# A change to a kernel

A Trainium2 kernel in raw Bass. Each change is traced through the code before it is run; then its result is given, and at the end why.

## The inputs

From the reference program:

~~~python
D_MODEL = 1024
BATCH = 1
SEQ = 1024
DEPTH = 2
CONV_CH = 512
CONV_W = 3
MLA_HEADS = 8
QK_NOPE = 64
QK_ROPE = 32
V_DIM = 64
Q_RANK = 384
KV_RANK = 256
ROPE_THETA = 10000.0
ATTN_BLOCK = 128
EVEN_SPLITS = (CONV_CH, 2 * CONV_CH, 3 * CONV_CH, 3 * CONV_CH + Q_RANK, 3 * CONV_CH + Q_RANK + KV_RANK)
EVEN_IN = 3 * CONV_CH + Q_RANK + KV_RANK + QK_ROPE
EVEN_MIX = CONV_CH + MLA_HEADS * V_DIM
SG_WIDTH = 1024
SG_GROUPS = 8
SG_CHUNK = 128
N_GROUPS = 4
EXP_PER_GROUP = 8
N_EXPERTS = N_GROUPS * EXP_PER_GROUP
TOP_K = 2
D_EXPERT = 512
MOE_BLOCK = 128
PLE_DIM = 256
N_EVEN = (DEPTH + 1) // 2
N_ODD = DEPTH // 2
NORM_EPS = 1e-6
NEG_INF = -1e30
kernel_name = "hybrid_conv_mla_sgmlp_hmoe"
~~~

The reference program's inputs, by name, type and shape:

~~~text
x: float32 [1, 1024, 1024]
p: float32 [2, 1, 1024, 256]
positions: int32 [1, 1024]
norm_mix: float32 [2, 1024]
norm_ffn: float32 [2, 1024]
w_in_e: float32 [1, 1024, 2208]
conv_w: float32 [1, 3, 512]
q_norm: float32 [1, 384]
w_q_up: float32 [1, 384, 768]
kv_norm: float32 [1, 256]
w_kv_up: float32 [1, 256, 1024]
w_out_e: float32 [1, 1024, 1024]
w_in_o: float32 [1, 1024, 2048]
v_norm: float32 [1, 1024]
w_s: float32 [1, 8, 128, 128]
b_s: float32 [1, 8, 128]
w_out_o: float32 [1, 1024, 1024]
w_router_group: float32 [2, 1024, 4]
w_router_expert: float32 [2, 1024, 32]
w_gate: float32 [2, 32, 1024, 512]
w_up: float32 [2, 32, 1024, 512]
w_down: float32 [2, 32, 512, 1024]
norm_ple: float32 [2, 1024]
w_ple_gate: float32 [2, 1024, 1024]
w_ple_proj: float32 [2, 256, 1024]
final_norm: float32 [1024]
~~~

## The kernel

This version passes the check below. Parts that the changes do not touch are left out, as marked.

~~~python
from contextlib import ExitStack
import numpy as np
import concourse.bass as bass
from concourse import mybir
F32 = mybir.dt.float32
F32R = mybir.dt.float32r
I32 = mybir.dt.int32
BF16 = mybir.dt.bfloat16
ALU = mybir.AluOpType
ACT = mybir.ActivationFunctionType
AXX = mybir.AxisListType.X
P = 128
D = 1024
T = 1024
NT = T // P
KD = D // P
# ... lines 17 to 21 left out
H, NOPE, ROPE, VD = 8, 64, 32, 64
DQK = NOPE + ROPE
# ... lines 24 to 26 left out
UNIT = 2048
RING = 6
SPLIT = 4
# ... lines 30 to 38 left out
class Tally:
    def __init__(self, sem):
        self.sem, self.base, self.k = sem, 0, 0
    def inc(self, ins, n=1):
# ... lines 43 to 55 left out
class Count:
    def __init__(self, sem, base):
        self.sem, self.base = sem, base
    def __call__(self, n):
        return self.sem, n + self.base
def program(nc, A, out):
    with ExitStack() as ctx:
# ... lines 63 to 68 left out
        def count(name, total):
            c, at = counts.get(name) or (sem(name), 0)
            counts[name] = c, at + total
            return Count(c, at)
# ... lines 73 to 81 stand in the diff
        causal = keep("causal", [P, P])
        ones_b = keep("ones_b", [P, P], BF16)
# ... lines 84 to 86 left out
        ss = keep("ss", [P, NT])
        rstd = keep("rstd", [P, NT])
# ... lines 89 to 93 left out
        gain = keep("gain", [P, D])
        fence = keep("fence", [P, 10])
        ARENA = top[0]
# ... lines 97 to 102 stand in the diff
                assert self.at <= SBUF_END, (name, self.at - SBUF_END)
                return t
        banks = ctx.enter_context(nc.psum_tensor("banks", [P, 8 * 512], F32))
        def bank(b, n=1):
            return banks[:, b * 512:(b + n) * 512]
# ... lines 108 to 115 left out
        ring_full = [sem(f"ring_full{i}") for i in range(RING)]
        unit_pe = sem("unit_pe")
        unit_dve = sem("unit_dve")
        class Stream:
            def __init__(self):
                self.owner = []
                self.n_pe = self.n_dve = 0
            def dense(self, n):
                first = len(self.owner)
                for _ in range(n):
                    self.n_pe += 1
                    self.owner.append((unit_pe, self.n_pe))
                return first
            def expert(self, n):
                first = len(self.owner)
# ... lines 131 to 134 left out
            def wait_free(self, sp, u):
                if u >= RING:
                    sp.wait_ge(*self.owner[u - RING])
        stream = Stream()
        def full(eng, u):
            eng.wait_ge(ring_full[u % RING], 16 * (u // RING + 1))
        def load_unit(sp, u, src, n, parts=P):
            stream.wait_free(sp, u)
# ... lines 143 to 149 stand in the diff
                self.s_g = count("norm_gain", 16)
                self.s_ss = count("norm_squares", NT)
                self.s_mean = count("norm_mean", 2)
                self.s_root = count("norm_root", 2)
                self.s_xn = count("norm_xn", NT)
                self.s_tr = count("norm_tr", 2 * NT)
                self.s_evA = count("norm_evA", NT)
                self.s_evD = count("norm_evD", NT)
                self.s_st = [count(f"norm_store{i}", 16 * NT // self.nbuf) for i in range(self.nbuf)] \
                    if store is not None else None
                self.done = [self.s_evA(NT), self.s_evD(NT)]
            def sp(self, sp):
                if self.prior:
                    sp.wait_ge(*self.prior.s_xn(NT))
                sp.dma_start(gain[:], self.gain_row.partition_broadcast(P)).then_inc(self.s_g.sem, 16)
            def sp_store(self, sp):
                for t in range(NT):
                    sp.wait_ge(*self.s_xn(t + 1))
                    sp.dma_start(self.store[t * P:(t + 1) * P, :], self.xn[:, t % self.nbuf, :])\
                      .then_inc(self.s_st[t % self.nbuf].sem, 16)
            def act(self, act, last=None):
                def square(t):
# ... lines 172 to 188 stand in the diff
                    if t >= 1:
                        square(t - 1)
# ... lines 191 to 200 stand in the diff
                    dve.tensor_scalar(rstd[:, 4 * n:4 * n + 4], ss[:, 4 * n:4 * n + 4], 1.0 / D, EPS,
                                      ALU.mult, ALU.add).then_inc(self.s_mean.sem, 1)
# ... lines 203 to 221 stand in the diff
                mean(0)
                last(5)
                invert(0)
                dve.wait_ge(*self.s_g(16))
# ... lines 226 to 228 left out
                last(7)
                scale(2)
                mean(1)
# ... lines 232 to 283 stand in the diff
                  .then_inc(s_x[n], 16)
            sp.dma_start(cols[:], A["cols"]).then_inc(s_load, 16)
        def setup_pool(pool):
            pool.memset(ident[:], 0.0).then_inc(pool_chain.sem, 1)
# ... lines 288 to 304 left out
        yt0 = a0("yt", [P, KD, T])
# ... lines 306 to 313 left out
        pt = xt0[:, 4:6, :]
# ... lines 315 to 319 left out
        REG = slice(64, 96)
# ... lines 321 to 331 left out
        s_wh = [sem("s_wh0"), sem("s_wh1")]
# ... lines 333 to 346 left out
        s_yte = sem("s_yte")
        def in_sp(sp):
            sp.dma_start(posi[REG, :], A["positions"].partition_broadcast(32)).then_inc(s_pos, 16)
            for n, (u, w) in enumerate(zip(in_units, IN_W)):
                src = A["w_in_kv"] if n == 1 else A["w_in_e"][4 if n == 0 else n - 2]
# ... lines 352 to 376 left out
        WQ = 3 * DQK
        def head_product(pe, dst, m, hf, b):
            rank, nk, first, step, w = ((cq, 3, 0, DQK, DQK), (ckv, 2, WQ, NOPE, NOPE))[m]
# ... lines 380 to 421 left out
        def in_act(act):
            for g, group in enumerate(GROUPS):
# ... lines 424 to 427 left out
                src = bank(g % 8)
                if group[0] == "in":
# ... lines 430 to 433 left out
                    elif n == 1:
                        dst, src = (ckv[:, b, sl], src) if b < 2 else (rt[REG, 0, sl], src[REG, :])
# ... lines 436 to 586 left out
        def att_pe(pe):
            ahead(pe, s_ptr, s_pv)
            def scores(i, n, last=False):
# ... lines 590 to 597 left out
                for c in range(0, (b + 1) * P, 512):
                    w = min(512, (b + 1) * P - c)
                    dst = bank(2 * (n % 2), 2)[:, c:c + w]
                    last = c + w == (b + 1) * P
# ... lines 602 to 642 left out
        def pt_out(eng, write, parity, s_done, i, n):
            for nn, j0, cnt, g in PT_GROUPS:
                if nn == n and g % 2 == parity:
                    eng.wait_ge(s_ptr, GT * i + (g + 2))
                    eng.wait_ge(s_pv, STEPS * i + (max(n - 1, 0) + 1))
                    write(pt[:, n % 2, j0 * P:(j0 + cnt) * P], bank(4 + g % 2)[:, 0:cnt * P]).then_inc(s_done, 1)
        def att_act(act):
            ahead(act, s_qkv, s_exp, s_pta)
            def exps(i, n):
# ... lines 652 to 656 left out
                act.activation(prob[:, n % 2, 0:w], bank(2 * (n % 2), 2)[:, 0:w], ACT.Exp,
                               bias=lrow[:, 2 * NT + b:2 * NT + b + 1],
                               accum_out=lrow[:, u * NT + b:u * NT + b + 1]).then_inc(s_exp, 1)
            def turn(i, last):
                for n in range(STEPS):
                    u, b = n // NT, n % NT
# ... lines 663 to 668 stand in the diff
            exps(0, 0)
            turns(act, turn)
        def att_dve(dve):
# ... lines 672 to 685 left out
            def turn(i, last):
                for n in range(STEPS):
                    u, b = n // NT, n % NT
# ... lines 689 to 694 stand in the diff
                        rope_step(dve, 1 - u, b - 3)
# ... lines 696 to 704 left out
        def yt_pe(pe):
            pe.wait_ge(s_o, 1 + H * NT)
            for t in range(NT):
                if t >= 2:
                    pe.wait_ge(s_yte, t - 1)
# ... lines 710 to 712 left out
        def yt_act(act):
            for t in range(NT):
                act.wait_ge(s_yt, t + 1)
# ... lines 716 to 738 stand in the diff
                tag = self.tag = f"m{l}_"
                a = Arena(tag)
                self.hi = a("hi", [P, SPLIT, UNIT], F32R)
# ... lines 742 to 748 left out
                self.y = a("y", [P, 2, D])
                self.xf = a("xf", [P, D])
                self.hf = a("hf", [P, F])
# ... lines 752 to 757 stand in the diff
                self.oh = b("oh", [P, 2, NT, E])
# ... lines 759 to 771 left out
                self.q_s = b("q_s", [P, 2 * NT, P], BF16)
# ... lines 773 to 781 stand in the diff
                def S(n, total):
                    return count("moe_" + n, total)
# ... lines 784 to 795 left out
                self.s_of, self.s_ow, self.s_oi, self.s_ox, self.s_op, self.s_oa, self.s_od, self.s_oy = (
                    Count(sem(f"beyond{l}_{n}"), 0)
# ... lines 798 to 802 left out
            def tile(self, t):
                return self.s_comb(2 * t + 2)
# ... lines 805 to 857 left out
            def route_dve(self, dve):
# ... lines 859 to 887 left out
                for k in range(2):
                    m, first, oh = sm[:, 2 + k, :], sm[:, 8 + k, :], self.oh[:, k]
# ... lines 890 to 985 left out
            def full(self, eng, e, r, what, half):
                u, ur = self.unit(e, what, half), self.unit(r, what, half)
                g0, gr = self.first, self.first + self.unit(r, what, half)
                turns = gr // RING + 1
                if isinstance(e, int):
                    eng.wait_ge(ring_full[gr % RING], 16 * turns)
                else:
                    eng.wait_ge(ring_full[gr % RING], (e - r) * 16 + 16 * turns)
# ... lines 994 to 999 left out
            def sp(self, sp):
                self.over_loop(sp, lambda e, r: [self.load(sp, x, rx, w, hf)
                                                 for (x, w), (rx, _) in zip(self.steps(e), self.steps(r))
                                                 for hf in range(2)])
# ... lines 1004 to 1090 left out
            def act(self, act):
                def x_hi(e, r):
                    act.wait_ge(*self.s_xtr(e + 1))
                    if not isinstance(e, int) or e >= 2:
                        act.wait_ge(*self.s_use(self.used(e - 2, "u")))
                    act.activation(self.xh[:, r % 2, :], bank(0, 2), ACT.Copy).then_inc(self.s_xh.sem, 1)
# ... lines 1097 to 1130 left out
            def dve(self, dve):
                def x_lo(e, r):
                    dve.wait_ge(*self.s_xh(e + 1))
                    dve.tensor_tensor(self.xl[:, r % 2, :], bank(0, 2), self.xh[:, r % 2, :].bitcast(F32),
                                      ALU.subtract).then_inc(self.s_xl.sem, 1)
# ... lines 1136 to 1170 left out
            def pool(self, pool):
                def gather(e):
                    self.gather(pool, idx_x[:, e:e + 1], self.xg[:, e % 2, :]).then_inc(self.s_gx[e % 2].sem, 16)
                def store(e):
# ... lines 1175 to 1195 left out
            def beyond_sp(self, sp):
                sp.wait_ge(unit_dve, stream.owner[self.first + 6 * E - 1][1])
                n = self.number(sp)
                with sp.If(n > 0):
                    with sp.Fori(0, n) as j:
                        sp.wait_ge(*self.s_of(j + 1))
                        e = sp.value_load(ov_e[0:1, bass.ds(j, 1)], min_val=0, max_val=E - 1)
                        for m, (w, q) in enumerate((("w_gate", KD), ("w_up", KD), ("w_down", F // P))):
                            src = A[w][self.l].rearrange("e (p q) n -> e p (q n)", q=q)[bass.ds(e, 1)]
# ... lines 1205 to 1269 left out
            def beyond_dve(self, dve):
                n = self.number(dve)
                with dve.If(n > 0):
                    with dve.Fori(0, n) as j:
                        dve.wait_ge(*self.s_oa(4 * j + 2))
                        dve.tensor_tensor(self.hm[:], self.sg[:], bank(3), ALU.mult).then_inc(self.s_od.sem, 1)
            def combine_pool(self, pool, rows):
                both = y_dram.rearrange("(k t p) d -> t p k d", k=2, p=P)
                for t in range(NT):
                    if t >= ROWS:
                        pool.wait_ge(*self.s_comb(2 * (t - ROWS + 1)))
                    pool.dma_start(rows[:, t % ROWS, :, :], both[t]).then_inc(self.s_row[t % ROWS].sem, 16)
            def combine_dve(self, dve, rows, t):
                dve.wait_ge(*self.s_row[t % ROWS](16 * (t // ROWS + 1)))
                for k in range(2):
                    if k:
                        dve.wait_ge(*self.s_comb(2 * t + 1))
                    dve.scalar_tensor_tensor(h[:, t, :], rows[:, t % ROWS, k, :],
                                             w_tok[:, k * NT + t:k * NT + t + 1], h[:, t, :],
                                             ALU.mult, ALU.add).then_inc(self.s_comb.sem, 1)
        class Ple:
# ... lines 1291 to 1320 stand in the diff
                for g in range(2 * NT):
                    t, c = divmod(g, 2)
                    if g < 2:
                        full(pe, self.proj_units + c)
# ... lines 1325 to 1331 stand in the diff
                pe.wait_ge(*self.s_pr(2 * NT))
                pe.nop().then_inc(unit_pe, 2)
            def act_proj(self, act, t):
# ... lines 1335 to 1375 stand in the diff
                self.xt = a("xt", [P, KD, T])
                self.ut = a("ut", [P, KD, T])
                self.v = a("v", [P, NT, SG])
                self.ws = a("ws", [P, SGG, P])
                self.bs = a("bs", [P, SGG, P])
                self.tmp = a("tmp", [P, 2, 512])
                self.norm = NormTranspose(A["norm_mix"][1:2, :], self.xt, self.v[:, 0:4, :], ready)
                self.units = [stream.dense(2) for _ in range(4)]
                self.s_ws, self.s_bs, self.s_mask, self.s_u, self.s_ue, self.s_v, self.s_ve, self.s_sq, self.s_r, self.s_vs, self.s_s, self.s_t, self.s_y = (
                    Count(sem("gmlp_" + n), 0) for n in ("ws", "bs", "mask", "u", "ue", "v", "ve", "sq", "r", "vs", "s", "t", "y"))
            def sp(self, sp):
                for c, u in enumerate(self.units):
# ... lines 1388 to 1394 stand in the diff
            def pool(self, pool):
                pool.wait_ge(*self.s_ws(16))
                pool.affine_select(out=self.ws[:], in_=self.ws[:], compare_op=ALU.is_ge, fill=0.0, base=0,
                                   pattern=[[0, SGG], [1, P]], channel_multiplier=-1).then_inc(self.s_mask.sem, 1)
            def pe(self, pe):
# ... lines 1400 to 1437 left out
                for g in range(SGG):
                    for hf in range(2):
# ... lines 1440 to 1446 left out
                        ins.then_inc(self.s_s.sem, 1)
            def act(self, act):
                for g in range(16):
                    b, hf = divmod(g, 2)
                    act.wait_ge(*self.s_u(g + 1))
                    act.activation(self.ut[:, b, hf * 512:(hf + 1) * 512], bank(4 + g % 4),
                                   ACT.Gelu_apprx_tanh).then_inc(self.s_ue.sem, 1)
                for n in range(16):
                    c, t = divmod(n, NT)
                    act.wait_ge(*self.s_v(n + 1))
                    act.activation(self.v[:, t, c * 512:(c + 1) * 512], bank(n % 4),
                                   ACT.Gelu_apprx_tanh).then_inc(self.s_ve.sem, 1)
                act.wait_ge(*self.s_ve(16))
                for t in range(NT):
                    act.activation(self.xt[:, t, :], self.v[:, t, :], ACT.Square,
# ... lines 1462 to 1467 stand in the diff
                dve.wait_ge(*self.s_r(2))
                dve_chain.link(dve, dve.reciprocal(rstd[:], rstd[:]))
# ... lines 1470 to 1474 left out
                for n in range(16):
# ... lines 1476 to 1478 left out
                    dve.wait_ge(*self.s_s(n + 1))
                    dve.scalar_tensor_tensor(tmp.rearrange("p (t c) -> p t c", c=P),
                                             bank(4 + n % 4).rearrange("p (t c) -> p t c", c=P),
                                             cols[:, C_VN + g:C_VN + g + 1],
                                             self.bs[:, g, :].unsqueeze(1).to_broadcast([P, 4, P]),
# ... lines 1484 to 1489 stand in the diff
                self.s_g, self.s_ss, self.s_mean, self.s_root, self.s_o, self.s_out = (
                    Count(sem("final_" + n), 0) for n in ("gain", "squares", "mean", "root", "o", "out"))
            def sp(self, sp):
                sp.wait_ge(*self.prior.s_xn(NT))
                sp.dma_start(gain[:], A["final_norm"].partition_broadcast(P)).then_inc(self.s_g.sem, 16)
                for t in range(NT):
                    sp.wait_ge(*self.s_o(t + 1))
                    sp.dma_start(out[t * P:(t + 1) * P, :], h[:, t, :]).then_inc(self.s_out.sem, 16)
                sp.wait_ge(*self.s_out(16 * NT))
            def act(self, act, last):
                def square(t):
# ... lines 1501 to 1507 stand in the diff
                    act.activation(rstd[:, 4 * n:4 * n + 4], rstd[:, 4 * n:4 * n + 4], ACT.Sqrt)\
                       .then_inc(self.s_root.sem, 1)
# ... lines 1510 to 1517 left out
            def dve(self, dve, last):
                def mean(n):
                    dve.wait_ge(*self.s_ss(4 * n + 4))
                    dve.tensor_scalar(rstd[:, 4 * n:4 * n + 4], ss[:, 4 * n:4 * n + 4], 1.0 / D, EPS,
                                      ALU.mult, ALU.add).then_inc(self.s_mean.sem, 1)
                def scale(n):
                    dve.wait_ge(*self.s_root(n // 4 + 1))
                    if n % 4 == 0:
                        dve_chain.link(dve, dve.reciprocal(rstd[:, n:n + 4], rstd[:, n:n + 4]))
                    dve.scalar_tensor_tensor(h[:, n, :], h[:, n, :], rstd[:, n:n + 1], gain[:],
                                             ALU.mult, ALU.mult).then_inc(self.s_o.sem, 1)
# ... lines 1529 to 1532 left out
                dve.wait_ge(*self.s_g(16))
# ... lines 1534 to 1540 left out
                for t in range(4, NT):
                    scale(t)
# ... lines 1543 to 1549 stand in the diff
        block = ctx.enter_context(nc.Block())
        @block.sync
        def _(sp):
            setup_sp(sp)
# ... lines 1554 to 1560 stand in the diff
                moe.norm.sp_store(sp)
                ple.norm.sp(sp)
                moe.sp(sp)
                moe.beyond_sp(sp)
                ple.sp(sp)
# ... lines 1566 to 1574 stand in the diff
            setup_pool(pool)
            for moe, ple in ((moe0, ple0), (moe1, ple1)):
                moe.iotas(pool)
# ... lines 1578 to 1583 left out
        def _(act):
            norm0.act(act)
            in_act(act)
# ... lines 1587 to 1626 stand in the diff
                pe.wait_ge(s, v)
# ... lines 1628 to 1633 left out
            for moe, ple in ((moe0, ple0), (moe1, ple1)):
                moe.norm.pe(pe)
                moe.route_pe(pe)
# ... lines 1637 to 1643 stand in the diff
                    gate1.pe(pe)
                    out1.pe(pe)
def _panels(w, width):
# ... lines 1647 to 1653 left out
    half = ROPE // 2
# ... lines 1655 to 1691 left out
~~~

## The check

Each version is built for the chip and then run in the instruction-level simulator with its race detector on. The run must end, and the outputs must be finite and agree with the reference within bounds. A version can fail by a data race, a semaphore race, a deadlock, NaN or inf, wrong values, a read of memory that it has not written, or a refusal by the build. The simulator fills memory that was never written with NaN and refuses most reads of bytes that still belong to an earlier tile.

## Change 1, to the kernel above

~~~diff
--- before.py
+++ after.py
@@ -73,9 +73,10 @@
         top = [(nc.sbuf_base + 63) // 64 * 64]
         def keep(name, shape, dt=F32):
             t = nc.alloc_sbuf_tensor_at(name, shape, dt, offset=top[0])
-            top[0] += (int(np.prod(shape[1:])) * 4 + 31) // 32 * 32
+            top[0] += (int(np.prod(shape[1:])) * (2 if dt is BF16 else 4) + 31) // 32 * 32
             return t
         h = keep("h", [P, NT, D])
+        ring_lo = nc.alloc_sbuf_tensor_at("ring_lo", [P, RING, UNIT], F32R, offset=top[0])
         ring = keep("ring", [P, RING, UNIT])
         ident = keep("ident", [P, P])
         ones = keep("ones", [P, P])
@@ -97,6 +98,9 @@
         class Arena:
             def __init__(self, tag):
                 self.tag, self.at = tag, ARENA
+            def go(self, kib):
+                self.at = ARENA + kib * 1024
+                return self
             def __call__(self, name, shape, dt=F32):
                 t = nc.alloc_sbuf_tensor_at(f"{self.tag}_{name}", shape, dt, offset=self.at)
                 self.at += (int(np.prod(shape[1:])) * 4 + 31) // 32 * 32
@@ -143,7 +147,8 @@
             sp.dma_start(ring[:, u % RING, 0:n], src).then_inc(ring_full[u % RING], 16)
         class NormTranspose:
             prior = None
-            def __init__(self, gain_row, xt, xn, ready, store=None):
+            def __init__(self, gain_row, xt, xn, ready, store=None, product=None):
+                self.product = product
                 self.gain_row, self.xt, self.xn, self.ready, self.store = gain_row, xt, xn, ready, store
                 self.prior, NormTranspose.prior = NormTranspose.prior, self
                 self.nbuf = xn.shape[1]
@@ -172,17 +177,12 @@
                     act.wait_ge(*self.ready(t))
                     if t:
                         act.wait_ge(*self.s_ss(t))
-                    act.activation(bank(2, 2), h[:, t, :], ACT.Square, accum_out=ss[:, t:t + 1])\
+                    act.activation(bank(6, 2), h[:, t, :], ACT.Square, accum_out=ss[:, t:t + 1])\
                        .then_inc(self.s_ss.sem, 1)
                 def root(n):
                     act.wait_ge(*self.s_mean(n + 1))
                     act.activation(rstd[:, 4 * n:4 * n + 4], rstd[:, 4 * n:4 * n + 4], ACT.Sqrt)\
                        .then_inc(self.s_root.sem, 1)
-                def out(t):
-                    act.wait_ge(*self.s_tr(2 * t + 1))
-                    act.activation(self.xt[:, 0:4, t * P:(t + 1) * P],
-                                   bank(2 * (t % 2)).rearrange("p (k c) -> p k c", c=P),
-                                   ACT.Copy).then_inc(self.s_evA.sem, 1)
                 for t in range(NT):
                     if last:
                         last(t)
@@ -191,10 +191,35 @@
                     if t == 5:
                         root(0)
                 square(NT - 1)
-                out(0)
+                self.out_act(act, 0)
                 root(1)
-                for t in range(1, NT):
-                    out(t)
+                for t in range(1, 2 if self.product else NT):
+                    self.out_act(act, t)
+            def out_act(self, act, t):
+                if self.product:
+                    act.wait_ge(*self.s_tr(2 * t + 2))
+                    self.product.x_hi(act, t, bank(2 * (t % 2), 2))
+                else:
+                    act.wait_ge(*self.s_tr(2 * t + 1))
+                    act.activation(self.xt[:, 0:4, t * P:(t + 1) * P],
+                                   bank(2 * (t % 2)).rearrange("p (k c) -> p k c", c=P),
+                                   ACT.Copy).then_inc(self.s_evA.sem, 1)
+            def out_dve(self, dve, t):
+                if self.product:
+                    self.product.x_lo(dve, t, bank(2 * (t % 2), 2))
+                else:
+                    dve.wait_ge(*self.s_tr(2 * t + 2))
+                    dve.tensor_copy(self.xt[:, 4:8, t * P:(t + 1) * P],
+                                    bank(2 * (t % 2) + 1).rearrange("p (k c) -> p k c", c=P))\
+                       .then_inc(self.s_evD.sem, 1)
+            def scale(self, dve, t):
+                b = t % self.nbuf
+                if t >= self.nbuf:
+                    dve.wait_ge(*self.s_tr(2 * (t - self.nbuf + 1)))
+                    if self.s_st:
+                        dve.wait_ge(*self.s_st[b](16 * (t // self.nbuf)))
+                dve.scalar_tensor_tensor(self.xn[:, b, :], h[:, t, :], rstd[:, t:t + 1], gain[:],
+                                         ALU.mult, ALU.mult).then_inc(self.s_xn.sem, 1)
             def dve(self, dve, last=None):
                 def mean(n):
                     dve.wait_ge(*self.s_ss(4 * n + 4))
@@ -203,19 +228,7 @@
                 def invert(n):
                     dve.wait_ge(*self.s_root(n + 1))
                     dve_chain.link(dve, dve.reciprocal(rstd[:, 4 * n:4 * n + 4], rstd[:, 4 * n:4 * n + 4]))
-                def scale(t):
-                    b = t % self.nbuf
-                    if t >= self.nbuf:
-                        dve.wait_ge(*self.s_tr(2 * (t - self.nbuf + 1)))
-                        if self.s_st:
-                            dve.wait_ge(*self.s_st[b](16 * (t // self.nbuf)))
-                    dve.scalar_tensor_tensor(self.xn[:, b, :], h[:, t, :], rstd[:, t:t + 1], gain[:],
-                                             ALU.mult, ALU.mult).then_inc(self.s_xn.sem, 1)
-                def out(t):
-                    dve.wait_ge(*self.s_tr(2 * t + 2))
-                    dve.tensor_copy(self.xt[:, 4:8, t * P:(t + 1) * P],
-                                    bank(2 * (t % 2) + 1).rearrange("p (k c) -> p k c", c=P))\
-                       .then_inc(self.s_evD.sem, 1)
+                scale, out = (lambda t: self.scale(dve, t)), (lambda t: self.out_dve(dve, t))
                 last = last or (lambda t: None)
                 for t in range(5):
                     last(t)
@@ -232,52 +245,78 @@
                 out(0)
                 scale(3)
                 invert(1)
-                for t in range(1, NT):
+                for t in range(1, 2 if self.product else NT):
                     out(t)
                     if t + 3 < NT:
                         scale(t + 3)
+            def tile_dve(self, dve, t):
+                if t + 2 < NT:
+                    self.out_dve(dve, t + 2)
+                if t + 5 < NT:
+                    self.scale(dve, t + 5)
+            def transposes(self, pe, t):
+                pe.wait_ge(*self.s_xn(t + 1))
+                for half in range(2):
+                    if t >= 2:
+                        pe.wait_ge(*(self.product.s_xl if self.product else (self.s_evA, self.s_evD)[half])(t - 1))
+                    for k in range(4):
+                        ins = pe.transpose(bank(2 * (t % 2) + half)[:, k * P:(k + 1) * P],
+                                           self.xn[:, t % self.nbuf, (4 * half + k) * P:(4 * half + k + 1) * P],
+                                           ident[:])
+                    ins.then_inc(self.s_tr.sem, 1)
             def pe(self, pe):
                 for t in range(NT):
-                    pe.wait_ge(*self.s_xn(t + 1))
-                    if t == 1:
-                        pe.wait_ge(*self.s_ss(NT))
-                    for half in range(2):
-                        if t >= 2:
-                            pe.wait_ge(*(self.s_evA, self.s_evD)[half](t - 1))
-                        for k in range(4):
-                            ins = pe.transpose(bank(2 * (t % 2) + half)[:, k * P:(k + 1) * P],
-                                               self.xn[:, t % self.nbuf, (4 * half + k) * P:(4 * half + k + 1) * P],
-                                               ident[:])
-                        ins.then_inc(self.s_tr.sem, 1)
-        class TokenMajor:
-            def __init__(self, tag, xt, panels, kd, width, first_bank=4, nbanks=4):
-                self.xt, self.panels, self.kd, self.width = xt, panels, kd, width
-                self.units = [stream.dense(2) for _ in panels]
-                self.b0, self.nb = first_bank, nbanks
-                self.n = len(panels) * NT
-                self.s_mm = count("out_mm", self.n)
-                self.s_take = count("out_take", self.n)
+                    self.transposes(pe, t)
+        class TileProduct:
+            def __init__(self, panels, hi, xh, xl, taken):
+                self.panels, self.hi, self.xh, self.xl, self.taken = panels, hi, xh, xl, taken
+                self.first = stream.dense(4)
+                self.s_wh, self.s_wl = count("dense_w_hi", 4), count("dense_w_lo", 4)
+                self.s_xh, self.s_xl = count("dense_x_hi", NT), count("dense_x_lo", NT)
+                self.s_mm = count("dense_mm", 2 * NT)
             def sp(self, sp):
-                for u, src in zip(self.units, self.panels):
-                    for half in range(2):
-                        load_unit(sp, u + half, src[:, half * UNIT:(half + 1) * UNIT], UNIT)
-            def pe(self, pe, ready):
-                for s, v in ready:
-                    pe.wait_ge(s, v)
-                for c, u in enumerate(self.units):
-                    for t in range(NT):
-                        g = c * NT + t
-                        if g >= self.nb:
-                            pe.wait_ge(*self.s_take(g - self.nb + 1))
-                        for k in range(self.kd):
-                            if t == 0 and k % 4 == 0:
-                                full(pe, u + k // 4)
-                            w = ring[:, (u + k // 4) % RING, (k % 4) * 512:(k % 4 + 1) * 512]
-                            ins = pe.matmul(bank(self.b0 + g % self.nb), self.xt[:, k, t * P:(t + 1) * P], w,
-                                            start=(k == 0), stop=(k == self.kd - 1))
-                        ins.then_inc(self.s_mm.sem, 1)
-            def bank_of(self, g):
-                return bank(self.b0 + g % self.nb)
+                for n in range(4):
+                    load_unit(sp, self.first + n, self.panels[n // 2][:, n % 2 * UNIT:(n % 2 + 1) * UNIT], UNIT)
+            def slot(self, n):
+                return (self.first + n) % RING
+            def w_hi(self, act, n):
+                full(act, self.first + n)
+                act.activation(self.hi[n], ring[:, self.slot(n), :], ACT.Copy).then_inc(self.s_wh.sem, 1)
+            def w_lo(self, dve, n):
+                dve.wait_ge(*self.s_wh(n + 1))
+                dve.tensor_tensor(ring_lo[:, self.slot(n), :], ring[:, self.slot(n), :], self.hi[n].bitcast(F32),
+                                  ALU.subtract).then_inc(self.s_wl.sem, 1)
+            def x_hi(self, act, t, src):
+                if t >= 2:
+                    act.wait_ge(*self.s_mm(2 * (t - 1)))
+                act.activation(self.as_(self.xh, t, src), src, ACT.Copy).then_inc(self.s_xh.sem, 1)
+            def x_lo(self, dve, t, src):
+                dve.wait_ge(*self.s_xh(t + 1))
+                dve.tensor_tensor(self.as_(self.xl, t, src), src, self.as_(self.xh, t, src).bitcast(F32),
+                                  ALU.subtract).then_inc(self.s_xl.sem, 1)
+            def as_(self, x, t, src):
+                b = x[:, t % 2, :]
+                return b.rearrange("p (k c) -> p k c", c=P) if len(src.shape) == 3 else b
+            def pe(self, pe, t):
+                pe.wait_ge(*self.s_xl(t + 1))
+                for c in range(2):
+                    if t >= 1:
+                        pe.wait_ge(*self.taken(2 * t + c - 1))
+                    for k in range(KD):
+                        n = 2 * c + k // 4
+                        if t == 0 and k % 4 == 0:
+                            pe.wait_ge(*self.s_wl(n + 1))
+                        xs = slice(k * P, (k + 1) * P)
+                        ws = slice(k % 4 * 512, (k % 4 + 1) * 512)
+                        x_hi, x_lo = self.xh[:, t % 2, xs], self.xl[:, t % 2, xs]
+                        w_hi, w_lo = self.hi[n][:, ws], ring_lo[:, self.slot(n), ws]
+                        pe.matmul(bank(4 + c), x_hi, w_hi, start=(k == 0), stop=False)
+                        pe.matmul(bank(4 + c), x_hi, w_lo, start=False, stop=False)
+                        ins = pe.matmul(bank(4 + c), x_lo, w_hi, start=False, stop=(k == KD - 1))
+                    ins.then_inc(self.s_mm.sem, 1)
+                if t == NT - 1:
+                    pe.wait_ge(*self.s_mm(2 * NT))
+                    pe.nop().then_inc(unit_pe, 4)
         def setup_sp(sp):
             for n in range(4):
                 sp.dma_start(h[:, 2 * n:2 * n + 2, :], A["x"].rearrange("(t p) d -> p t d", p=P)[:, 2 * n:2 * n + 2, :])\
@@ -663,6 +702,8 @@
                     if not (last and n + 1 == STEPS):
                         exps(i, n + 1)
                     pt_out(act, lambda o, x: act.activation(o, x, ACT.Copy), 0, s_pta, i, n)
+                    if last and n in SPLIT_STEPS:
+                        out0.g.w_hi(act, SPLIT_STEPS.index(n))
                     if b < 4 and not (last and u == 1):
                         act.wait_ge(s_proj, 8 * i + (4 * u + b + 1))
                         head_copy(act, bank(FILL[b]), b // 2, b % 2, 1 - u).then_inc(s_qkv, 1)
@@ -689,6 +730,8 @@
                     if not (last and n + 1 == STEPS):
                         row_max(i, n + 1)
                     pt_out(dve, dve.tensor_copy, 1, s_ptd, i, n)
+                    if last and n in SPLIT_STEPS:
+                        out0.g.w_lo(dve, SPLIT_STEPS.index(n))
                     if 3 <= b < 7 and not (last and u == 1):
                         if b == 3:
                             dve.wait_ge(s_qkv, 8 * i + (4 * u + 3))
@@ -716,23 +759,41 @@
                 act.activation(yt0[:, 4:8, t * P:(t + 1) * P], bank(t % 2).rearrange("p (k c) -> p k c", c=P),
                                ACT.Copy).then_inc(s_yte, 1)
         class OutProj:
-            def __init__(self, tag, xt, w, ready):
-                self.g = TokenMajor(tag, xt, [w[c] for c in range(2)], KD, 512)
-                self.ready = ready
-            def sp(self, sp):
-                self.g.sp(sp)
+            def __init__(self, tag, xt, w, hi_at):
+                self.xt = xt
+                a = Arena(tag)
+                hi = [a.go(kib)(f"hi{n}", [P, UNIT], F32R)[:] for n, kib in enumerate(hi_at)]
+                a.go(92)
+                xh, xl = a("xh", [P, 2, D], F32R), a("xl", [P, 2, D], F32R)
+                self.s_take = count("out_take", 2 * NT)
+                self.g = TileProduct([w[0], w[1]], hi, xh, xl, self.s_take)
+            def tile(self, t):
+                return self.s_take(2 * t + 2)
+            def x(self, t):
+                return self.xt[:, :, t * P:(t + 1) * P]
             def pe(self, pe):
-                self.g.pe(pe, self.ready)
-                pe.wait_ge(*self.g.s_mm(self.g.n))
-                pe.nop().then_inc(unit_pe, 4)
-            def tile(self, t):
-                return self.g.s_take(NT + t + 1)
-            def dve(self, dve, c, t):
-                n = c * NT + t
-                dve.wait_ge(*self.g.s_mm(n + 1))
-                dve.tensor_tensor(h[:, t, c * 512:(c + 1) * 512], h[:, t, c * 512:(c + 1) * 512],
-                                  self.g.bank_of(n), ALU.add).then_inc(self.g.s_take.sem, 1)
-        out0 = OutProj("out0", yt0, A["w_out_e"], [(s_yte, NT)])
+                for t in range(NT):
+                    self.g.pe(pe, t)
+            def act(self, act, t):
+                if t + 2 < NT:
+                    self.g.x_hi(act, t + 2, self.x(t + 2))
+            def dve(self, dve, t):
+                for c in range(2):
+                    dve.wait_ge(*self.g.s_mm(2 * t + c + 1))
+                    dve.tensor_tensor(h[:, t, c * 512:(c + 1) * 512], h[:, t, c * 512:(c + 1) * 512],
+                                      bank(4 + c), ALU.add).then_inc(self.s_take.sem, 1)
+                if t + 2 < NT:
+                    self.g.x_lo(dve, t + 2, self.x(t + 2))
+        out0 = OutProj("out0", yt0, A["w_out_e"], (64, 72, 80, 16))
+        SPLIT_STEPS = (NT + 1, NT + 3, NT + 5)
+        def out0_act(act):
+            out0.g.x_hi(act, 0, out0.x(0))
+            out0.g.w_hi(act, 3)
+            out0.g.x_hi(act, 1, out0.x(1))
+        def out0_dve(dve):
+            out0.g.x_lo(dve, 0, out0.x(0))
+            out0.g.w_lo(dve, 3)
+            out0.g.x_lo(dve, 1, out0.x(1))
         class Moe:
             def __init__(self, l, ready):
                 self.l = l
@@ -752,6 +813,8 @@
                 self.ovi = a("ovi", [P, 2], I32)
                 self.xg = a("xg", [P, 2, D])
                 b = Arena(tag + "r")
+                self.xn = b("xn", [P, 4, D])
+                b.go(32)
                 self.xt = b("xt", [P, KD, T])
                 self.lgt = b("lgt", [P, T])
                 self.lg = b("lg", [P, NT, NG + E])
@@ -773,9 +836,7 @@
                 self.q_b = b("q_b", [P, 2 * NT, NB])
                 self.q_v = b("q_v", [P, 2 * NT, 2, NB], BF16)
                 self.tab = b("tab", [P, 3, NB])
-                assert b.at <= ARENA + 64 * 1024
-                b.at = ARENA + 64 * 1024
-                self.xn = b("xn", [P, 4, D])
+                assert b.at <= ARENA + 102 * 1024
                 self.ovc = b("ovc", [P, OVB, E])
                 self.ovf = b("ovf", [P, OVB + 1])
                 self.norm = NormTranspose(A["norm_ffn"][l:l + 1, :], self.xt, self.xn, ready, store=xn_dram)
@@ -1291,30 +1352,30 @@
             def __init__(self, l, ready):
                 a = Arena(f"p{l}")
                 self.l = l
-                self.xt = a("xt", [P, KD, T])
                 self.proj = a("proj", [P, NT, D])
+                xh, xl = a("xh", [P, 2, D], F32R), a("xl", [P, 2, D], F32R)
+                hi = [a(f"hi{n}", [P, UNIT], F32R)[:] for n in range(2)]
                 self.xn = a("xn", [P, 4, D])
                 self.rows = a("rows", [P, ROWS, 2, D])
-                self.sg = self.rows[:, 0, :, :].rearrange("p a (b c) -> p (a b) c", c=512)
                 self.pt = a("pt", [P, 2, T])
-                self.norm = NormTranspose(A["norm_ple"][l:l + 1, :], self.xt, self.xn, ready)
-                self.s_p, self.s_pr, self.s_pro, self.s_g, self.s_sg, self.s_mul, self.s_add = (
+                self.sg = a("sg", [P, 2, 512])
+                a.go(96)
+                hi += [a(f"hi{n}", [P, UNIT], F32R)[:] for n in (2, 3)]
+                self.s_p, self.s_pr, self.s_pro, self.s_sg, self.s_mul, self.s_add = (
                     count("ple_" + n, t) for n, t in (("p", 16), ("proj", 2 * NT), ("proj_out", 2 * NT),
-                                                      ("gate", 2 * NT), ("sigmoid", 2 * NT), ("mul", 2 * NT),
-                                                      ("add", 2 * NT)))
+                                                      ("sigmoid", 2 * NT), ("mul", 2 * NT), ("add", 2 * NT)))
                 self.proj_units = stream.dense(2)
-                self.units = [stream.dense(2) for _ in range(2)]
+                self.g = TileProduct([A["w_ple_gate"][l, c] for c in range(2)], hi, xh, xl, self.s_sg)
+                self.norm = NormTranspose(A["norm_ple"][l:l + 1, :], None, self.xn, ready, product=self.g)
             def tile(self, t):
-                return self.s_add(NT + t + 1)
+                return self.s_add(2 * t + 2)
             def sp(self, sp):
                 load_unit(sp, self.proj_units, A["w_ple_proj"][self.l, 0], 2 * 512)
                 sp.dma_start(self.pt[:], A["p_t"][self.l]).then_inc(self.s_p.sem, 16)
                 load_unit(sp, self.proj_units + 1, A["w_ple_proj"][self.l, 1], 2 * 512)
             def sp_gate(self, sp):
                 sp.wait_ge(*self.s_pr(NT))
-                for c, u in enumerate(self.units):
-                    for half in range(2):
-                        load_unit(sp, u + half, A["w_ple_gate"][self.l, c][:, half * UNIT:(half + 1) * UNIT], UNIT)
+                self.g.sp(sp)
             def pe_proj(self, pe, moe):
                 pe.wait_ge(*moe.s_odone(1))
                 pe.wait_ge(*self.s_p(16))
@@ -1325,7 +1386,7 @@
                     if g >= 4:
                         pe.wait_ge(*self.s_pro(g - 3))
                     for k in range(2):
-                        ins = pe.matmul(bank(4 + g % 4), self.pt[:, k, t * P:(t + 1) * P],
+                        ins = pe.matmul(bank(g % 4), self.pt[:, k, t * P:(t + 1) * P],
                                         ring[:, (self.proj_units + c) % RING, k * 512:(k + 1) * 512],
                                         start=(k == 0), stop=(k == 1))
                     ins.then_inc(self.s_pr.sem, 1)
@@ -1335,41 +1396,40 @@
                 for c in range(2):
                     g = 2 * t + c
                     act.wait_ge(*self.s_pr(g + 1))
-                    act.activation(self.proj[:, t, c * 512:(c + 1) * 512], bank(4 + g % 4), ACT.Copy)\
+                    act.activation(self.proj[:, t, c * 512:(c + 1) * 512], bank(g % 4), ACT.Copy)\
                        .then_inc(self.s_pro.sem, 1)
             def pe(self, pe):
-                for s, v in self.norm.done:
-                    pe.wait_ge(s, v)
-                for c, u in enumerate(self.units):
-                    for t in range(NT):
-                        g = c * NT + t
-                        if g < 4:
-                            pe.wait_ge(*self.s_pro(2 * NT - 3 + g))
-                        else:
-                            pe.wait_ge(*self.s_sg(g - 3))
-                        for k in range(KD):
-                            if t == 0 and k % 4 == 0:
-                                full(pe, u + k // 4)
-                            ins = pe.matmul(bank(4 + g % 4), self.xt[:, k, t * P:(t + 1) * P],
-                                            ring[:, (u + k // 4) % RING, (k % 4) * 512:(k % 4 + 1) * 512],
-                                            start=(k == 0), stop=(k == KD - 1))
-                        ins.then_inc(self.s_g.sem, 1)
-                    pe.wait_ge(*self.s_g((c + 1) * NT))
-                    pe.nop().then_inc(unit_pe, 2)
-            def act(self, act, c, t):
-                g = c * NT + t
-                act.wait_ge(*self.s_g(g + 1))
-                if g >= 4:
-                    act.wait_ge(*self.s_add(g - 3))
-                act.activation(self.sg[:, g % 4, :], bank(4 + g % 4), ACT.Sigmoid).then_inc(self.s_sg.sem, 1)
-            def dve(self, dve, c, t):
-                g = c * NT + t
-                hs = h[:, t, c * 512:(c + 1) * 512]
-                dve.wait_ge(*self.s_sg(g + 1))
-                dve.tensor_tensor(self.sg[:, g % 4, :], self.sg[:, g % 4, :], self.proj[:, t, c * 512:(c + 1) * 512],
-                                  ALU.mult).then_inc(self.s_mul.sem, 1)
-                dve.wait_ge(*self.s_mul(g + 1))
-                dve.tensor_tensor(hs, hs, self.sg[:, g % 4, :], ALU.add).then_inc(self.s_add.sem, 1)
+                pe.wait_ge(*self.s_pro(2 * NT))
+                self.norm.transposes(pe, 0)
+                for t in range(NT):
+                    if t + 1 < NT:
+                        self.norm.transposes(pe, t + 1)
+                    self.g.pe(pe, t)
+            def split_act(self, act):
+                for n in range(4):
+                    self.g.w_hi(act, n)
+            def split_dve(self, dve):
+                for n in range(4):
+                    self.g.w_lo(dve, n)
+            def act(self, act, t):
+                for c in range(2):
+                    g = 2 * t + c
+                    act.wait_ge(*self.g.s_mm(g + 1))
+                    if g >= 2:
+                        act.wait_ge(*self.s_add(g - 1))
+                    act.activation(self.sg[:, c, :], bank(4 + c), ACT.Sigmoid).then_inc(self.s_sg.sem, 1)
+                if t + 2 < NT:
+                    self.norm.out_act(act, t + 2)
+            def dve(self, dve, t):
+                for c in range(2):
+                    g = 2 * t + c
+                    hs = h[:, t, c * 512:(c + 1) * 512]
+                    dve.wait_ge(*self.s_sg(g + 1))
+                    dve.tensor_tensor(self.sg[:, c, :], self.sg[:, c, :], self.proj[:, t, c * 512:(c + 1) * 512],
+                                      ALU.mult).then_inc(self.s_mul.sem, 1)
+                    dve.wait_ge(*self.s_mul(g + 1))
+                    dve.tensor_tensor(hs, hs, self.sg[:, c, :], ALU.add).then_inc(self.s_add.sem, 1)
+                self.norm.tile_dve(dve, t)
         class SpatialGate:
             def __init__(self, ready):
                 a = Arena("mix1")
@@ -1388,7 +1448,7 @@
                     for half in range(2):
                         load_unit(sp, u + half, A["w_in_o"][c][:, half * UNIT:(half + 1) * UNIT], UNIT)
             def sp_small(self, sp):
-                sp.wait_ge(*self.norm.prior.s_tr(2 * NT))
+                sp.wait_ge(*self.norm.prior.product.s_mm(2 * NT))
                 sp.dma_start(self.ws[:], A["w_s_t"]).then_inc(self.s_ws.sem, 16)
                 sp.dma_start(self.bs[:].rearrange("p g t -> p (g t)"), A["b_s"].partition_broadcast(P))\
                   .then_inc(self.s_bs.sem, 16)
@@ -1462,6 +1522,14 @@
                                    accum_out=ss[:, t:t + 1]).then_inc(self.s_sq.sem, 1)
                 act.wait_ge(*self.s_r(1))
                 act.activation(rstd[:], rstd[:], ACT.Sqrt).then_inc(self.s_r.sem, 1)
+                for n in range(2):
+                    out1.g.w_hi(act, n)
+                act.wait_ge(*self.s_s(16))
+                for n in range(2, 4):
+                    out1.g.w_hi(act, n)
+                act.wait_ge(*self.s_y(16))
+                for t in range(2):
+                    out1.g.x_hi(act, t, out1.x(t))
             def dve(self, dve):
                 dve.wait_ge(*self.s_sq(NT))
                 dve.tensor_scalar(rstd[:], ss[:], 1.0 / SG, EPS, ALU.mult, ALU.add).then_inc(self.s_r.sem, 1)
@@ -1484,6 +1552,12 @@
                                              ALU.mult, ALU.add).then_inc(self.s_t.sem, 1)
                     dve.wait_ge(*self.s_t(n + 1))
                     dve.tensor_tensor(uts, uts, tmp, ALU.mult).then_inc(self.s_y.sem, 1)
+                    if n in (0, 8):
+                        out1.g.w_lo(dve, n // 8)
+                for n in range(2):
+                    out1.g.w_lo(dve, n + 2)
+                for t in range(2):
+                    out1.g.x_lo(dve, t, out1.x(t))
         class Final:
             def __init__(self, ready):
                 self.ready, self.prior = ready, NormTranspose.prior
@@ -1501,7 +1575,7 @@
                     act.wait_ge(*self.ready(t))
                     if t:
                         act.wait_ge(*self.s_ss(t))
-                    act.activation(bank(2, 2), h[:, t, :], ACT.Square, accum_out=ss[:, t:t + 1])\
+                    act.activation(bank(6, 2), h[:, t, :], ACT.Square, accum_out=ss[:, t:t + 1])\
                        .then_inc(self.s_ss.sem, 1)
                 def root(n):
                     act.wait_ge(*self.s_mean(n + 1))
@@ -1543,7 +1617,7 @@
         moe0 = Moe(0, out0.tile)
         ple0 = Ple(0, moe0.tile)
         gate1 = SpatialGate(ple0.tile)
-        out1 = OutProj("out1", gate1.ut, A["w_out_o"], [gate1.s_y(16)])
+        out1 = OutProj("out1", gate1.ut, A["w_out_o"], (16, 24, 64, 72))
         moe1 = Moe(1, out1.tile)
         ple1 = Ple(1, moe1.tile)
         final = Final(ple1.tile)
@@ -1554,7 +1628,7 @@
             norm0.sp(sp)
             in_sp(sp)
             att_sp(sp)
-            out0.sp(sp)
+            out0.g.sp(sp)
             for moe, ple in ((moe0, ple0), (moe1, ple1)):
                 moe.norm.sp(sp)
                 moe.route_sp(sp)
@@ -1566,9 +1640,9 @@
                 ple.sp_gate(sp)
                 if moe is moe0:
                     gate1.norm.sp(sp)
+                    gate1.sp(sp)
                     gate1.sp_small(sp)
-                    gate1.sp(sp)
-                    out1.sp(sp)
+                    out1.g.sp(sp)
             final.sp(sp)
         @block.gpsimd
         def _(pool):
@@ -1587,40 +1661,38 @@
             values_out(act, lambda o, x: act.activation(o, x, ACT.Copy), 0, s_va)
             att_act(act)
             yt_act(act)
-            for moe, ple in ((moe0, ple0), (moe1, ple1)):
-                moe.norm.act(act)
+            out0_act(act)
+            for moe, ple, out_proj in ((moe0, ple0, out0), (moe1, ple1, out1)):
+                moe.norm.act(act, lambda t: out_proj.act(act, t))
                 moe.route_act(act)
                 moe.act(act)
                 moe.beyond_act(act)
                 ple.norm.act(act, lambda t: ple.act_proj(act, t))
-                for t in range(NT):
-                    ple.act(act, 0, t)
+                ple.split_act(act)
                 if moe is moe0:
-                    gate1.norm.act(act, lambda t: ple.act(act, 1, t))
+                    gate1.norm.act(act, lambda t: ple.act(act, t))
                     gate1.act(act)
                 else:
-                    final.act(act, lambda t: ple.act(act, 1, t))
+                    final.act(act, lambda t: ple.act(act, t))
         @block.vector
         def _(dve):
             norm0.dve(dve)
             in_dve(dve)
             values_out(dve, dve.tensor_copy, 1, s_vd)
             att_dve(dve)
+            out0_dve(dve)
             for moe, ple, out_proj in ((moe0, ple0, out0), (moe1, ple1, out1)):
-                for t in range(NT):
-                    out_proj.dve(dve, 0, t)
-                moe.norm.dve(dve, lambda t: out_proj.dve(dve, 1, t))
+                moe.norm.dve(dve, lambda t: out_proj.dve(dve, t))
                 moe.route_dve(dve)
                 moe.dve(dve)
                 moe.beyond_dve(dve)
                 ple.norm.dve(dve, lambda t: moe.combine_dve(dve, ple.rows, t))
-                for t in range(NT):
-                    ple.dve(dve, 0, t)
+                ple.split_dve(dve)
                 if moe is moe0:
-                    gate1.norm.dve(dve, lambda t: ple.dve(dve, 1, t))
+                    gate1.norm.dve(dve, lambda t: ple.dve(dve, t))
                     gate1.dve(dve)
                 else:
-                    final.dve(dve, lambda t: ple.dve(dve, 1, t))
+                    final.dve(dve, lambda t: ple.dve(dve, t))
         @block.tensor
         def _(pe):
             for s, v in CONSTS:
@@ -1637,7 +1709,6 @@
                 moe.pe(pe)
                 moe.beyond_pe(pe)
                 ple.pe_proj(pe, moe)
-                ple.norm.pe(pe)
                 ple.pe(pe)
                 if moe is moe0:
                     gate1.norm.pe(pe)
~~~

### Trace

**Step 1. The diff, hunk by hunk.**
- `keep` sizes BF16 at 2 bytes; new `ring_lo` (F32R) lies over `ring`; `Arena.go` sets the address.
- `NormTranspose` takes `product`. Squares move from `bank(2, 2)` to `bank(6, 2)`. `out` and `scale` become methods. With a product the outs go to `x_hi`/`x_lo`, and only tiles 0 and 1 are done inside `act`/`dve`. `transposes` loses the `s_ss(NT)` wait.
- `TokenMajor` becomes `TileProduct`: 4 ring units, hi/lo splits, three matmuls per k, banks 4 and 5, counts `dense_*`.
- Attention gets `w_hi`/`w_lo` at steps 9, 11, 13 of the last turn.
- `OutProj` is tile-major: hi at given KiB, xh/xl at 92 to 108 KiB.
- `Moe`: xn at 0 to 16, xt from 32, limit 102 KiB.
- `Ple`: no xt, proj at 0, new xh, xl, hi, sg; projection on banks 0 to 3; gate tile-major.
- `SpatialGate`: `sp_small` waits on `product.s_mm(16)`; out1 splits added on both engines.
- `Final`: squares to banks 6 and 7. Block bodies are reordered to match.

**Step 2. Squares on banks 6 and 7.** Is any writer there at that time? The gate and out products write only `bank(4 + c)`, and the Ple projection writes `bank(g % 4)`. Square t is ordered behind square t-1 by `act.wait_ge(*self.s_ss(t))`. Transposes use banks 0 to 3, so the removed `s_ss(NT)` wait guarded an overlap that is gone.

**Step 3. ring_lo in place.** `w_lo` reads `ring` and writes the same bytes element for element, after `s_wh(n + 1)`, so `w_hi` has read them. PE waits `s_wl(n + 1)` at t=0. The slot is refilled only after `pe.wait_ge(*self.s_mm(2 * NT))` and the nop with 4. Four units are taken by `dense(4)`, and four are released.

**Step 4. out0.** ACT `x_hi(0)` reads yt0 tile 0 with no wait of its own. The last `act.wait_ge(s_yt, 8)` follows PE's `pe.wait_ge(s_yte, 6)`, so tiles 0 to 5 have landed. Tiles 6 and 7 are read later, behind `s_mm(10)` and `s_mm(12)`, which depend on later ACT increments; ACT is strict FIFO. `x_lo(t)` waits `s_xh(t + 1)`. PE at t=1, c=0 waits `taken(1)`, the add that read bank 4; at t=7, c=1 it waits `taken(14)`, the add of tile 6 on bank 5. xh slot t%2 is rewritten after `s_mm(2 * (t - 1))`, which ends tile t-2. Whether attention has left 64 to 88 KiB by steps 9 to 13 rests on left-out lines.

**Step 5. Ple memory.** proj 0-32, xh 32-40, xl 40-48, hi0/hi1 48-64, xn 64-80, rows from 80. `ROWS` is not printed, but rows and pt keep their old start, since the 32 KiB taken by xt equals the 32 KiB of xh, xl and two hi. hi2 and hi3 at 96 to 112 are written after the last square, hence after `s_comb(16)`, and after `s_pr(16)`, so rows and pt have no reader left. The place of sg depends on `ROWS` and cannot be settled.

**Step 6. Ple pipeline.** Can it stall? ACT does x_hi(0), root(1), x_hi(1), then splits 0 to 3. DVE does x_lo(0), scale(3), invert(1), x_lo(1), scale(4), then splits. PE does transposes 0 and 1, then tile 0 after `s_xl(1)` and `s_wl(1..4)`. `ple.act(0)` issues x_hi(2), which waits `s_tr(6)`; PE issues transposes(2) at t=1 after `s_xl(1)` and `s_xn(3)`, with no dependence on tile 1's product. `tile_dve(0)` scales tile 5; `tile_dve(2)` scales tile 7, before gate1's `mean(0)` touches rstd. At t=7 the last matmuls wait `s_xl(8)`, given by `out_dve(7)` in turn 5. The chain runs to its end.

**Step 7. Shared counts.** Do totals still match increments? `count(name, total)` returns a base and advances it by `total`: `counts[name] = c, at + total`. Every `NormTranspose`, with or without product, still runs
`self.s_evA = count("norm_evA", NT)` and `self.s_evD = count("norm_evD", NT)`.
The diff leaves those lines alone. Construction order gives bases norm0 = 0, moe0 = 8, ple0 = 16, gate1 = 24.

Increments: norm0 gives 8 and moe0 gives 8, through the `else` arm of `out_act`. ple0 has `product=self.g`, so `out_act` takes `self.product.x_hi(...)`, whose increment is `self.s_xh.sem`, that is `dense_x_hi`. `out_dve` likewise increments `dense_x_lo`. Neither arm touches norm_evA or norm_evD. After ple0 both semaphores stand at 16, while gate1's base is 24.

**Step 8. gate1.norm on PE.** gate1 is built without a product.
- t=0, t=1: no evacuation wait; transposes go to banks 0 to 3.
- t=2: `pe.wait_ge(*(... (self.s_evA, self.s_evD)[half])(t - 1))` is `norm_evA >= 24 + 1 = 25`.

ACT evacuates tile 0 on gate1's `s_tr(1)`, giving 17, and tile 1 on `s_tr(3)`, giving 18. For tile 2 it waits `s_tr(5)`, which only PE's transposes(2) can give. PE needs 25, and ACT can offer 18. DVE is in the same state on norm_evD. No other increment of these semaphores is printed: the old Ple made 8 of each in its `out`, and those went with the code. PE, ACT and DVE wait for ever.

**Step 9. Do the other shared counts keep step?** norm_tr gets 2 per tile in `transposes` for every norm. norm_xn gets 8 from `scale`: tiles 0-4 in `dve` and 5-7 in `tile_dve` for Ple. norm_squares, mean and root are unchanged. dense_w_* get 4, dense_x_* get 8 (0 and 1 outside, 2 to 7 in the turns), dense_mm gets 16. out_take gets 16. Only the two ev counts are short.

**Step 10. The rest.** `gate1.sp` before `sp_small`: units 6 and 7 need gate1 units 0 and 1 freed, and ws is needed only by the later spatial product, so this order adds no cycle. gate1's scale(0) writes 64-68 KiB after `last(5)`, whose x_lo(7) follows `s_tr(16)`, so ple0's xn is no longer read. out1's xh/xl over v, ws, bs and tmp follow `s_y(16)`. Nothing here comes ahead of Step 8.

**Step 11. Weighing.** The open points (attention memory, sg's address, total space) lie in left-out lines and show no fault. The shortfall of 8 in norm_evA and norm_evD is certain on every schedule: gate1's third transpose waits for 25 with at most 18 available. The forecast is a deadlock in gate1's norm, before any output is written.

Verdict before the run: it deadlocks (chance of passing: 4 in 100).

### Result

The version deadlocked.

~~~text
DeadlockException: Deadlock detected!
simulate(): machine quiescent with 54 timeline(s) still parked — deadlock:
  core 0 I-1152: parked on SemWait { wait: SyncWait { sync_type: semaphore, id: 207, ant_name: Some("gmlp_ws"), wait_mode: sem_ge_imm, wait_value: Some(16), wait_reg: None }, receive_overhead_ns: 35 }
  core 0 I-2488: parked on SemWait { wait: SyncWait { sync_type: semaphore, id: 122, ant_name: Some("norm_tr"), wait_mode: sem_ge_imm, wait_value: Some(53), wait_reg: None }, receive_overhead_ns: 8 }
[cut]
~~~

## Trying a fix

Steps 7 and 8 found it: `norm_tr` 53 is gate1's base 48 plus 5, ACT's wait for the third tile. `gmlp_ws` 16 is Pool's wait behind the same stall. The repair reserves no `norm_evA`/`norm_evD` counts where a product replaces both evacuations.

~~~diff
--- before.py
+++ after.py
@@ -159,6 +159,6 @@
                 self.s_xn = count("norm_xn", NT)
                 self.s_tr = count("norm_tr", 2 * NT)
-                self.s_evA = count("norm_evA", NT)
-                self.s_evD = count("norm_evD", NT)
+                self.s_evA = count("norm_evA", 0 if product else NT)
+                self.s_evD = count("norm_evD", 0 if product else NT)
                 self.s_st = [count(f"norm_store{i}", 16 * NT // self.nbuf) for i in range(self.nbuf)] \
                     if store is not None else None
~~~

Gate1's base becomes 16 and its third transpose waits for 17, which the evacuation of tile 0 supplies; moe1 starts at 24, again equal to the increments made. The product norms' `done` lists have no printed reader left. No address or other total changes. The main risk is a race or a wrong value in gate1, out1 or moe1, which the deadlock kept from running, above all where left-out Pool lines write the moved Moe tables. Chance of passing: 83 in 100.

The patched version passed the check.

The run confirms that making both reservations zero for a product norm clears the deadlock and that no later fault shows in the simulator; the patched version was not run on a chip. It is a cure: no wait is loosened, no order is added and no part of the change is given up. A product norm still builds `self.done` from counts it never raises. No printed line reads it, so nothing else in the printed code needs mending.

## Why change 1 failed

The rule is the code's own arithmetic in `count`: each reservation moves the next holder's base, so wherever another holder follows, a total must equal the increments made. Before the change every norm, ple0's included, ran its own `out` functions, which made the 8 increments each. A chip would hang too (not run): the hang page in the Trainium skill names an unsatisfiable semaphore wait as a cause.

The trace in hindsight. The forecast was right, and the deciding Steps 7 and 8 hold when recounted.

Step 10's order of `gate1.sp` before `sp_small` adds no cycle, but explains the parked `gmlp_ws` wait: `sp_small` stands behind the load of gate1's unit 6, which waits for unit 0 to be freed, and PE, still in `gate1.norm.pe`, has not come to `gate1.pe`. The doubts in Steps 4 and 5 about attention memory, `ROWS` and sg's address rested on left-out lines. The patched version's pass, with those lines unchanged, settles them for the simulator. No second fault showed.

To carry over. When a change lets some instances of a class skip increments on a semaphore shared through running bases, compare each instance's reserved total with the increments it really makes. Then recompute the first wait of the next instance.
